# A change to a kernel

A Trainium2 kernel in raw Bass. Each change is traced through the code before it is run; then its result is given, and at the end why.

## The inputs

From the reference program:

~~~python
D_MODEL = 1024
BATCH = 1
SEQ = 1024
DEPTH = 1
MIX_WIDTH = D_MODEL
DA_HEADS = 4
DA_QK_DIM = 64
DA_V_DIM = 2 * DA_QK_DIM
DA_WIDTH = DA_HEADS * DA_V_DIM
Q_BLOCK = 128
ML_HEADS = 4
ML_QK_DIM = 64
ML_V_DIM = 128
ML_WIDTH = ML_HEADS * ML_V_DIM
ML_CONV = 4
ML_CHUNK = 64
FORGET_BIAS_LO = 3.0
FORGET_BIAS_HI = 6.0
REL_BUCKETS = 32
REL_MAX_DIST = 128
N_EXPERTS = 32
TOP_K = 4
D_FF = D_MODEL
SWIGLU_LIMIT = 7.0
SWIGLU_ALPHA = 1.702
MOE_BLOCK = 128
NORM_EPS = 1e-5
DA_Q_COLS = DA_HEADS * 2 * DA_QK_DIM
DA_K_COLS = DA_HEADS * 2 * DA_QK_DIM
DA_V_COLS = DA_WIDTH
ML_Q_COLS = ML_HEADS * ML_QK_DIM
ML_K_COLS = ML_HEADS * ML_QK_DIM
ML_V_COLS = ML_WIDTH
ML_O_COLS = ML_WIDTH
ML_GATE_COLS = 2 * ML_HEADS
IN_COLS = DA_Q_COLS + DA_K_COLS + DA_V_COLS + ML_Q_COLS + ML_K_COLS + ML_V_COLS + ML_O_COLS + ML_GATE_COLS
kernel_name = "hymba_diffattn_mlstm_moe_block"
_drawn_inputs = setup_inputs
def setup_inputs(seed: int = 0) -> dict:
    key = jax.random.key(seed)
    ks = jax.random.split(key, 24)
    def nrm(k, shape, s):
        return s * jax.random.normal(k, shape, jnp.float32)
    forget_b = jnp.linspace(FORGET_BIAS_LO, FORGET_BIAS_HI, ML_HEADS, dtype=jnp.float32)[None] + nrm(ks[10], (DEPTH, ML_HEADS), 0.1)
    input_b = nrm(ks[11], (DEPTH, ML_HEADS), 0.1)
    return {
        "x": jax.random.normal(ks[0], (BATCH, SEQ, D_MODEL), jnp.float32),
        "norm_attn_g": 1.0 + nrm(ks[1], (DEPTH, D_MODEL), 0.02),
        "w_in": nrm(ks[2], (DEPTH, D_MODEL, IN_COLS), D_MODEL ** -0.5),
        "rel_bias_table": nrm(ks[3], (REL_BUCKETS, DA_HEADS), 0.5),
        "lambda_q1": nrm(ks[4], (DEPTH, DA_QK_DIM), 0.1),
        "lambda_k1": nrm(ks[5], (DEPTH, DA_QK_DIM), 0.1),
        "lambda_q2": nrm(ks[6], (DEPTH, DA_QK_DIM), 0.1),
        "lambda_k2": nrm(ks[7], (DEPTH, DA_QK_DIM), 0.1),
        "diff_norm_g": 1.0 + nrm(ks[8], (DEPTH, DA_WIDTH), 0.02),
        "mlstm_conv_w": nrm(ks[9], (DEPTH, ML_CONV, ML_Q_COLS + ML_K_COLS), 0.5),
        "mlstm_conv_b": nrm(ks[12], (DEPTH, ML_Q_COLS + ML_K_COLS), 0.02),
        "mlstm_gate_b": jnp.concatenate([input_b, forget_b], axis=-1),
        "mlstm_o_b": nrm(ks[13], (DEPTH, ML_WIDTH), 0.1),
        "mlstm_norm_g": 1.0 + nrm(ks[14], (DEPTH, ML_WIDTH), 0.02),
        "w_out": nrm(ks[15], (DEPTH, MIX_WIDTH, D_MODEL), MIX_WIDTH ** -0.5),
        "norm_ffn_g": 1.0 + nrm(ks[16], (DEPTH, D_MODEL), 0.02),
        "router_w": nrm(ks[17], (DEPTH, D_MODEL, N_EXPERTS), D_MODEL ** -0.5),
        "router_b": nrm(ks[18], (DEPTH, N_EXPERTS), 0.01),
        "expert_w_gu": nrm(ks[19], (DEPTH, N_EXPERTS, D_MODEL, 2 * D_FF), D_MODEL ** -0.5),
        "expert_b_gu": nrm(ks[20], (DEPTH, N_EXPERTS, 2 * D_FF), 0.01),
        "expert_w_down": nrm(ks[21], (DEPTH, N_EXPERTS, D_FF, D_MODEL), D_FF ** -0.5),
        "expert_b_down": nrm(ks[22], (DEPTH, N_EXPERTS, D_MODEL), 0.01),
        "final_norm_g": 1.0 + nrm(ks[23], (D_MODEL,), 0.02),
    }
def setup_inputs(seed=0):
    import zlib
    import numpy as np
    out = dict(_drawn_inputs(seed))
    spreads = {}
    factors = {'expert_b_gu': 8.0, 'expert_b_down': 8.0, 'final_norm_g': 2.91}
    for name, (base, spread) in spreads.items():
        noise = np.random.default_rng([zlib.crc32(name.encode()), seed]).standard_normal(out[name].shape)
        drawn = base * np.exp(spread * noise) if base else spread * noise
        out[name] = __import__('jax').numpy.asarray(drawn.astype(out[name].dtype))
    for name, factor in factors.items():
        out[name] = (out[name] * factor).astype(out[name].dtype)
    return out
~~~

## The kernel

This version passes the check below. Parts that the changes do not touch are left out, as marked.

~~~python
import math
from contextlib import ExitStack
import numpy as np
import concourse.bass as bass
from concourse import mybir
F32 = mybir.dt.float32
I32 = mybir.dt.int32
U32 = mybir.dt.uint32
ALU = mybir.AluOpType
ACT = mybir.ActivationFunctionType
AX = mybir.AxisListType.X
P = 128
SEQ = 1024
D = 1024
NT = SEQ // P
KD = D // P
HALF = 512
DAH, DQ, DV = 4, 64, 128
MLH = 4
# ... lines 20 to 24 left out
N_EXP, TOP_K, D_FF = 32, 4, 1024
NF = D_FF // P
LIMIT, ALPHA = 7.0, 1.702
ITEM = 256
LISTS = SEQ // P
# ... lines 30 to 36 stand in the diff
def bucket_rows():
    rel = np.arange(SEQ - 1, -1, -1)
    exact = REL_BUCKETS // 2
    large = exact + (np.log(np.maximum(rel, 1).astype(np.float32) / exact) / math.log(REL_MAX_DIST / exact)
# ... lines 41 to 43 left out
class Steps:
    def __init__(self, eng, sem):
        self.eng, self.sem, self.n, self.base = eng, sem, 0, 0
    def do(self, ins):
        self.n += 1
        ins.then_inc(self.sem, 1)
        self.eng.wait_ge(self.sem, self.base + self.n)
def build(nc, x, norm_attn_g, w_in, rel_bias_table, lambda_q1, lambda_k1, lambda_q2, lambda_k2,
# ... lines 52 to 58 left out
    w_gu = expert_w_gu.rearrange("l e (k p) (h f) -> (l e) h p k f", p=P, h=2)
    w_down = expert_w_down.rearrange("l e (k p) n -> (l e) p k n", p=P)
    strip_dram = nc.dram_tensor("strip_dram", [DAH, STRIP + 1], F32).ap()
    h2_dram = nc.dram_tensor("h2_dram", [SEQ, D], F32).ap()
    y_dram = nc.dram_tensor("y_dram", [SEQ * TOP_K, D], F32).ap()
    list_dram = nc.dram_tensor("list_dram", [P * N_EXP * LISTS, 1], I32).ap()
    with ExitStack() as ctx:
        def sb(name, shape, dt=F32):
            return ctx.enter_context(nc.sbuf_tensor(name, shape, dt))
        def sem(name):
            return ctx.enter_context(nc.semaphore(name))
        PS = ctx.enter_context(nc.psum_tensor("PS", [P, 8, HALF], F32))
        def bank(b):
            return PS[:, b, :]
        def banks2(b):
            return PS[:, b:b + 2, :].rearrange("p b n -> p (b n)")
        unit = [sb(f"unit{i}", [P, 4128 if i == 0 else 4096]) for i in range(6)]
        pairA, pairB = sb("pairA", [P, 8192]), sb("pairB", [P, 8192])
        unit10, unit11 = sb("unit10", [P, 4096]), sb("unit11", [P, 4096])
        scratch = sb("scratch", [P, 1024])
        def kn(t, k=KD):
            return t.rearrange("p (k n) -> p k n", k=k)
# ... lines 81 to 111 left out
        prob = [[u[:, 0:1024], u[:, 1024:2048]] for u in (unit[3], unit10)]
        prob.append([u[:, 3072:4096] for u in (unit[3], unit10)])
        probT = kn(unit[3][:, 2048:3072], 2)
        da_o = kn(unit10[:, 2048:2560], DAH)
        da_sq = kn(unit10[:, 2560:3072], DAH)
        mixT = kn(pairA[:, :])
        w_o = [kn(unit[5][:, :], 4), kn(unit[2][:, :], 4)]
        x1 = kn(pairB[:, :])
        h2 = kn(unit10[:, 0:2048], 2)
        h2T = [kn(unit10[:, 2048 + 1024 * i:3072 + 1024 * i]) for i in range(2)]
# ... lines 122 to 124 left out
        b_down = pairA[:, 6144:7168]
        g_allT = kn(pairA[:, 7168:8192])
        n_flags = ROUNDS * N_EXP
        flag, pos, pos2, val_c, packed = (unit10[0:1, n_flags * i:n_flags * (i + 1)] for i in range(5))
        eq = kn(unit10[0:1, 1024:1024 + MAX_EXTRA * n_flags], MAX_EXTRA)
# ... lines 130 to 145 stand in the diff
        out_sb = kn(unit11[:, 1024:4096], 3)
        ident, ones, before = sb("ident", [P, P]), sb("ones", [P, P]), sb("before", [P, P])
        vec = sb("vec", [P, V_ROWS])
# ... lines 149 to 156 left out
        rw = sb("rw", [P, KD, N_EXP])
# ... lines 158 to 170 left out
        cur_x, cur_y = sb("cur_x", [P, 2], I32), sb("cur_y", [P, 2], I32)
        b_gu = sb("b_gu", [P, N_EXP, 2 * NF])
        cur_b = sb("cur_b", [P, 2 * NF])
# ... lines 174 to 176 left out
        x_in = [sem(f"x_in{t}") for t in range(NT)]
        group_in = [sem(f"group_in{g}") for g in range(6)]
        (small_in, consts, vec_ps, vec_ready, strip_ps, strip_row_ready, strip_out, strip_in, mean_sq,
         rstd_ready, x_scaled, x_turned, hT_ready, proj_done, proj_evac, conv_done, sig_done, qk_done,
         log_f_part, em_in, em_ready, cols_ps, cols_ready, wide_ps, wide_ready,
         dve_step, act_step, pool_step) = (sem(n) for n in (
# ... lines 183 to 187 left out
        (ml_s_done, ml_e_ready, ml_d_ready, ml_w_ready, ml_h_done, ml_h_read, ml_norm_ready, ml_turned,
         ml_mixed, da_logits, da_max, da_exp, da_a_ready, da_aT_ps, da_aT_ready, da_o_done, da_o_read,
         da_norm_ready, da_turned, da_mixed, w_out_in0, w_out_in1) = (sem(n) for n in (
# ... lines 191 to 194 left out
        x_again_in = [sem(f"x_again_in{i}") for i in range(2)]
        h2_out = [sem(f"h2_out{i}") for i in range(2)]
        (out_proj_done, x1_ready, h2_ready, h2_turned, h2T_ready, logits_done, top_ready, gate_exp,
         chosen_ready, pos_ps, place_read, where_ready, list_clear, list_out, list_in, g_turned,
         g_allT_ready, down_bias_done, x1_full, b_gu_turned, b_gu_ready, b_down_in, items_ready,
         x_idx_ready, row_ids) = (sem(n) for n in (
             "out_proj_done", "x1_ready", "h2_ready", "h2_turned", "h2T_ready", "logits_done", "top_ready",
# ... lines 202 to 217 stand in the diff
            ml_squared, da_squared, sum_squared = (sem(n) for n in (
            "ident_ready", "table_in", "gate_w_in", "lambda_in", "router_in", "squared",
            "gain_rows_in", "bias_clear", "ml_divided", "ml_squared", "da_squared",
            "sum_squared"))
        y_back = [sem(f"y_back{i}") for i in range(4)]
        out_sent = [sem(f"out_sent{i}") for i in range(3)]
        def wide(ap, n):
            return ap.unsqueeze(len(ap.shape)).broadcast_to(list(ap.shape) + [n])
# ... lines 226 to 247 left out
        def _(sp):
            first_col = [1536, 0, 512, 1024, 2048, 2560]
            def load_group(g):
                c = first_col[g]
                sp.dma_start(group_w[g], w_in_k[:, :, c:c + HALF]).then_inc(group_in[g], 16)
# ... lines 253 to 270 left out
            shifted = bass.AP(strip_dram.tensor, 0, [[1, P], [STRIP + 1, DAH], [1, SEQ]])
            sp.dma_start(strip, shifted).then_inc(strip_in, 16)
            sp.wait_ge(proj_done, after_group[MO])
# ... lines 274 to 291 stand in the diff
            for t in range(NT):
                sp.wait_ge(h2_ready, t + 1)
# ... lines 294 to 314 stand in the diff
            last = sp.value_load(n_items[0:1, 0:1], min_val=N_EXP, max_val=ITEMS)
# ... lines 316 to 322 stand in the diff
                    sp.wait_ge(y_sum, t - 3)
                sp.dma_start(y_in[t % 4], y_dram[P * TOP_K * t:P * TOP_K * (t + 1), :]
                             .rearrange("(p c) d -> p c d", c=TOP_K)).then_inc(y_back[t % 4], 16)
# ... lines 326 to 328 left out
        def _(pool):
            step = Steps(pool, pool_step)
            pool.memset(gate_bias[:, :], 0.0).then_inc(gate_bias_clear, 1)
            step.do(pool.memset(ident[:, :], 0.0))
            pool.affine_select(out=ident[:, :], in_=ident[:, :], compare_op=ALU.not_equal, fill=1.0, base=0,
# ... lines 334 to 371 left out
            def to_lists(t):
                pool.wait_ge(where_ready, t + 1)
                pool.sem_inc(pool_waited, 1)
                for c in range(TOP_K):
                    pool.indirect_dma_start(
                        out=list_dram, out_offset=bass.IndirectOffsetOnAxis(ap=where[:, t, c:c + 1], axis=0),
                        in_=row_id[:, t, c:c + 1], in_offset=None).then_inc(list_out, 16)
# ... lines 379 to 389 left out
            pool.iota(val_c, pattern=[[2, ROUNDS], [LISTS, N_EXP]], base=2, channel_multiplier=0,
                      allow_small_or_imprecise_dtypes=True).then_inc(item_iotas, 1)
            pool.iota(order, pattern=[[1, MAX_EXTRA], [0, ROUNDS * N_EXP]], base=1, channel_multiplier=0,
                      allow_small_or_imprecise_dtypes=True).then_inc(item_iotas, 1)
            to_lists(NT - 1)
            last_x, last_y = pool.to_reg(SEQ - 1), pool.to_reg(SEQ * TOP_K - 1)
            def gather(i):
                for b in range(2):
                    pool.indirect_dma_start(
                        out=xg[:, b, :], out_offset=None, in_=h2_dram,
                        in_offset=bass.IndirectOffsetOnAxis(ap=cur_x[:, b:b + 1], axis=0),
                        bounds_check=last_x, oob_is_err=False).then_inc(xg_in, 16)
            pool.wait_ge(out_proj_done, NT)
            pool.wait_ge(cur_x_ready, 1)
            pool.sem_inc(pool_waited, 1)
# ... lines 405 to 426 stand in the diff
                                   ALU.pow).then_inc(rstd_ready, 1)
            pool.wait_ge(xg_in, 32 * last + 32)
        @block.tensor
        def _(pe):
            pe.wait_ge(ident_ready, 1)
            def turn_x(t):
# ... lines 433 to 435 left out
                for k in range(KD):
                    ins = pe.transpose(bank(4 + 2 * (t % 2) + k // 4)[:, P * (k % 4):P * (k % 4) + P],
                                       x_raw[:, t, P * k:P * k + P], ident[:, :])
# ... lines 439 to 463 left out
            pe.transpose(bank(0)[:, 0:KD], vec_rows[V_GA:V_GA + KD, :], ident[0:KD, 0:KD]).then_inc(vec_ps, 1)
# ... lines 465 to 472 left out
            pe.transpose(bank(5)[:, 0:V_ROWS], vec_rows, ident[0:V_ROWS, 0:V_ROWS]).then_inc(vec_ps, 1)
# ... lines 474 to 530 left out
            pe.wait_ge(v_ones, 1)
# ... lines 532 to 593 left out
            def out_project(t):
# ... lines 595 to 606 left out
                ins.then_inc(out_proj_done, 1)
# ... lines 608 to 641 left out
            for t in range(NT):
# ... lines 643 to 645 left out
                if t == NT - 2:
                    pe.wait_ge(b_gu_in, 16)
# ... lines 648 to 656 left out
            for t in range(NT):
                ins = pe.transpose(bank(4 + t // 4)[0:N_EXP, P * (t % 4):P * (t % 4) + P], g_all[:, t, :],
                                   ident[:, :])
# ... lines 660 to 664 left out
            for t in range(NT):
                if t >= 2:
                    pe.wait_ge(x1_full, t - 1)
                for half in range(2):
                    ins = pe.matmul(bank(2 * (t % 2) + half), g_allT[:, t, :],
                                    b_down[:, HALF * half:HALF * half + HALF], start=True, stop=True)
                ins.then_inc(down_bias_done, 1)
            def turn_rows(i):
                pe.wait_ge(xg_in, 32 * i + 32)
# ... lines 674 to 680 stand in the diff
                if len(widths) == 1:
                    body(widths[0])
                    return
                mid = len(widths) // 2
                with pe.If(n <= widths[mid - 1]):
# ... lines 686 to 695 stand in the diff
            pe.load(n_next, item_n[0:1, 0:1])
# ... lines 697 to 741 stand in the diff
            def square_x(t):
                act.wait_ge(x_in[t], 16)
                if t >= 2:
# ... lines 745 to 747 left out
            act.dma_start(vec_rows[V_GA:V_GA + KD, :], norm_attn_g.rearrange("l (k p) -> (l k) p", p=P)) \
# ... lines 749 to 751 left out
            for ap, row, n in ((norm_ffn_g, V_GF, 8), (diff_norm_g, V_GD, 4),
# ... lines 753 to 765 left out
            def take_strip():
                for half in range(2):
                    act.wait_ge(strip_ps, half + 1)
                    act.activation(strip_row[:, HALF * half:HALF * half + HALF], bank(6 + half)[0:DAH, :],
                                   ACT.Copy).then_inc(strip_row_ready, 1)
            for o, (kind, a, b) in enumerate(outs):
# ... lines 772 to 777 left out
                elif kind == GATE:
                    ins = act.activation(gate_rows[0:36, cols], bank(o % 4)[0:36, :], ACT.Identity,
                                         bias=gate_bias[0:36, :])
# ... lines 781 to 793 left out
                else:
                    act.wait_ge(vec_ready, 2)
                    ins = act.activation(o_gate[:, b, cols], bank(o % 4), ACT.Sigmoid,
                                         bias=vec[:, V_OB + b:V_OB + b + 1])
# ... lines 798 to 800 left out
                if o + 1 == after_group[GATE]:
# ... lines 802 to 804 left out
                    act.activation(row_a, row_a, ACT.Ln, bias=ones[0:MLH, 0:1]).then_inc(log_f_part, 1)
                if o + 1 == after_group[Q]:
                    for m in range(4):
                        act.wait_ge(conv_done, m + 1)
                        act.activation(ml_sig[:, m, :], ml_qk[:, m, :], ACT.Sigmoid).then_inc(sig_done, 1)
                if o + 1 == after_group[K]:
# ... lines 811 to 813 left out
                    for n in range(8):
                        act.wait_ge(wide_ps, n + 1)
                        act.activation(m_wide[:, n // 2, HALF * (n % 2):HALF * (n % 2) + HALF], bank(6 + n % 2),
                                       ACT.Copy).then_inc(wide_ready, 1)
            for n in range(8):
                act.wait_ge(strip_flipped, n + 1)
                act.activation(strip[:, n // 2, HALF * (n % 2):HALF * (n % 2) + HALF], bank(6 + n % 2),
                               ACT.Copy).then_inc(strip_ready, 1)
            act.wait_ge(lam_ready, 1)
            act.activation(lam[:, 2:4], lam[:, 0:2], ACT.Exp).then_inc(lam_exp, 1)
# ... lines 824 to 828 left out
            for u, (t, h, js) in enumerate(ml_units):
                if u >= 3:
                    act.wait_ge(ml_w_ready, u - 2)
                for n, j in enumerate(js):
                    if j == t:
                        act.wait_ge(ml_e_ready, MLH * t + h + 1)
                        src, bias = ml_e[:, (MLH * t + h) % 2, :], 0.0
# ... lines 836 to 852 left out
            for u in range(len(da_units) + 2):
                for js in (da_groups[u - 2] if u >= 2 else ()):
                    act.wait_ge(da_aT_ps, g + 1)
                    w = P * len(js)
                    act.activation(probT[:, g % 2, 0:w], bank(4 + g % 2)[:, 0:w], ACT.Copy).then_inc(da_aT_ready, 1)
# ... lines 858 to 862 left out
                if u % DAH == 1 and u > DAH:
# ... lines 864 to 867 left out
                    act.activation(da_o, kn(bank(6), DAH), ACT.Copy).then_inc(da_o_read, 1)
# ... lines 869 to 872 left out
            for t in range(NT):
                act.wait_ge(top_ready, t + 1)
                act.activation(gate[:, t, :], top8[:, 0:TOP_K], ACT.Exp, bias=small[:, 16:17],
                               accum_out=small[:, 17:18]).then_inc(gate_exp, 1)
            act.wait_ge(g_turned, 1)
            act.wait_ge(bias_clear, 1)
# ... lines 879 to 910 stand in the diff
                    if t >= 2:
                        act.wait_ge(sum_squared, t - 1)
                    act.activation(sum_squares[:, t % 2, :], x1[:, t, :], ACT.Square,
                                   accum_out=ssq[:, t:t + 1]).then_inc(sum_squared, 1)
                if t:
                    act.wait_ge(out_ready, t)
                    act.dma_start(out_rows[t - 1], out_sb[:, (t - 1) % 3, :]).then_inc(out_sent[(t - 1) % 3], 16)
        @block.vector
        def _(dve):
            step = Steps(dve, dve_step)
            def mean_square(t):
                dve.wait_ge(squared, t + 1)
                dve.tensor_scalar(ssq[:, t:t + 1], ssq[:, t:t + 1], 1.0 / D, EPS, ALU.mult, ALU.add).then_inc(mean_sq, 1)
# ... lines 924 to 929 left out
            for t in range(NT):
                if t + 1 < NT:
                    scale_x(t + 1)
                if t == 0:
                    dve.wait_ge(vec_ps, 1)
                    dve.tensor_copy(vec[:, 0:KD], bank(0)[:, 0:KD]).then_inc(vec_ready, 1)
# ... lines 936 to 945 left out
            dve.tensor_copy(vec[:, KD:V_ROWS], bank(5)[:, KD:V_ROWS]).then_inc(vec_ready, 1)
# ... lines 947 to 951 left out
            dve.tensor_scalar(gd_scaled[:, :], vec[:, V_GD:V_GD + 4], 1.0 - LAM_INIT, None,
                              ALU.mult).then_inc(lam_ready, 1)
# ... lines 954 to 967 left out
            dve.tensor_tensor(row_b, row_b, row_a, ALU.add).then_inc(em_in, 1)
# ... lines 969 to 989 left out
            dve.memset(ml_v[:, :, :, DV:DV + 1], 1.0).then_inc(v_ones, 1)
            step.do(dve.tensor_tensor(o_gate, o_gate, wide(vec[:, V_GM:V_GM + 4], SEQ), ALU.mult))
            dve.wait_ge(lam_exp, 1)
            step.do(dve.tensor_tensor(lam[:, 0:1], lam[:, 3:4], lam[:, 2:3], ALU.subtract))
            step.do(dve.tensor_scalar(lam[:, 1:2], lam[:, 0:1], -LAM_INIT, None, ALU.add))
            def head_mean_square(squared_heads, tiles):
                dve.wait_ge(squared_heads, MLH * tiles)
                dve.tensor_scalar(small[:, 0:4], small[:, 0:4], 1.0 / DV, EPS, ALU.mult, ALU.add).then_inc(mean_sq, 1)
# ... lines 998 to 1008 left out
            def ml_divide(t):
                if t:
                    dve.wait_ge(ml_turned, t)
                dve.tensor_tensor(ml_hr, ml_h[:, :, 0:DV], wide(small[:, 24:28], DV), ALU.mult).then_inc(ml_divided, 1)
            def ml_mean(t):
                head_mean_square(ml_squared, t + 1)
            def ml_norm(t):
                dve.wait_ge(rstd_ready, NT + t + 1)
                dve.tensor_tensor(ml_hr, ml_hr, wide(small[:, 4:8], DV), ALU.mult).then_inc(ml_norm_ready, 1)
# ... lines 1018 to 1062 left out
            def da_combine(u):
# ... lines 1064 to 1073 left out
                dve.scalar_tensor_tensor(out=p0, in0=p0, scalar=small[:, 20:21], in1=p1, op0=ALU.mult,
                                         op1=ALU.add).then_inc(da_a_ready, 1)
            def da_mean(t):
                head_mean_square(da_squared, t + 1)
            def da_norm(t):
                dve.wait_ge(rstd_ready, 2 * NT + t + 1)
                dve.tensor_tensor(da_o, da_o, wide(small[:, 4:8], DV), ALU.mult).then_inc(da_norm_ready, 1)
# ... lines 1081 to 1107 left out
            def residual(t):
                dve.wait_ge(out_proj_done, t + 1)
                dve.wait_ge(x_again_in[t % 2], 16 * (t // 2 + 1))
                dve.tensor_tensor(x1[:, t, :], banks2(2 * (t % 2)), x_again[:, t % 2, :], ALU.add).then_inc(x1_ready, 1)
# ... lines 1112 to 1116 left out
                dve.tensor_scalar(ssq[:, t:t + 1], ssq[:, t:t + 1], 1.0 / D, EPS, ALU.mult, ALU.add).then_inc(mean_sq, 1)
                dve.wait_ge(rstd_ready, 3 * NT + t + 1)
                dve.tensor_scalar(h2[:, t % 2, :], x1[:, t, :], rstd[:, t:t + 1], None, ALU.mult).then_inc(h2_ready, 1)
                for kb in range(2):
                    dve.wait_ge(h2_turned, 2 * t + kb + 1)
                    dve.tensor_tensor(h2T[t % 2][:, 4 * kb:4 * kb + 4, :], kn(bank(4 + kb), 4),
                                      wide(vec[:, V_GF + 4 * kb:V_GF + 4 * kb + 4], P), ALU.mult).then_inc(h2T_ready, 1)
# ... lines 1124 to 1147 left out
            def slots(t):
# ... lines 1149 to 1159 left out
                dve.scalar_tensor_tensor(out=where[:, t, :], in0=idxf[:, t, :], scalar=float(LISTS), in1=slot[:, t, :],
                                         op0=ALU.mult, op1=ALU.add).then_inc(where_ready, 1)
            def add_down_bias(t):
                dve.wait_ge(down_bias_done, t + 1)
                dve.tensor_tensor(x1[:, t, :], x1[:, t, :], banks2(2 * (t % 2)), ALU.add).then_inc(x1_full, 1)
            residual(0)
            for t in range(NT):
# ... lines 1167 to 1171 left out
                if t == NT - 1:
                    dve.memset(pairA[:, 6144:8192], 0.0).then_inc(bias_clear, 1)
# ... lines 1174 to 1179 left out
            dve.wait_ge(item_iotas, 2)
# ... lines 1181 to 1196 left out
            step.do(dve.tensor_reduce(got, eq, AX, ALU.add))
# ... lines 1198 to 1202 left out
            for tab in (item_e, item_col, item_n):
                dve.memset(tab[0:1, ITEMS:ITEMS + 1], 0)
            dve.tensor_scalar(item_n[0:1, extra], got_i[:, :], 8, None, ALU.logical_shift_right)
            step.do(dve.tensor_scalar(item_col[0:1, extra], got_i[:, :], 255, None, ALU.bitwise_and))
            dve.tensor_scalar(item_e[0:1, extra], item_col[0:1, extra], 3, None, ALU.logical_shift_right)
            dve.tensor_scalar(n_items[:, :], src[:, N - 1:N], float(N_EXP), None, ALU.add).then_inc(items_ready, 1)
            dve.wait_ge(list_in, 16)
# ... lines 1210 to 1215 stand in the diff
            last = dve.value_load(n_items[0:1, 0:1], min_val=N_EXP, max_val=ITEMS)
# ... lines 1217 to 1228 stand in the diff
                    step.base, step.n = start + per_item * i, 0
# ... lines 1230 to 1256 stand in the diff
                dve.wait_ge(sum_squared, t + 1)
                dve.tensor_scalar(ssq[:, t:t + 1], ssq[:, t:t + 1], 1.0 / D, EPS, ALU.mult, ALU.add).then_inc(mean_sq, 1)
            def tail_norm(t):
# ... lines 1260 to 1262 left out
                dve.scalar_tensor_tensor(out=out_sb[:, t % 3, :], in0=x1[:, t, :], scalar=rstd[:, t:t + 1],
                                         in1=gain_wide, op0=ALU.mult, op1=ALU.mult).then_inc(out_ready, 1)
            for t in range(NT):
                dve.wait_ge(y_back[t % 4], 16 * (t // 4 + 1))
                for c in range(TOP_K):
                    ins = dve.scalar_tensor_tensor(out=x1[:, t, :], in0=y_in[t % 4][:, c, :], scalar=gate[:, t, c:c + 1],
                                                   in1=x1[:, t, :], op0=ALU.mult, op1=ALU.add)
# ... lines 1270 to 1273 left out
                ins.then_inc(y_sum, 1)
# ... lines 1275 to 1295 left out
~~~

## The check

Each version is built for the chip and then run in the instruction-level simulator with its race detector on. The run must end, and the outputs must be finite and agree with the reference within bounds. A version can fail by a data race, a semaphore race, a deadlock, NaN or inf, wrong values, a read of memory that it has not written, or a refusal by the build. The simulator fills memory that was never written with NaN and refuses most reads of bytes that still belong to an earlier tile.

## Change 1, to the kernel above

~~~diff
--- before.py
+++ after.py
@@ -30,7 +30,8 @@
 MAX_EXTRA = 15
 ITEMS = N_EXP + MAX_EXTRA
 ROUNDS = SEQ // ITEM - 1
-WIDTHS = list(range(64, ITEM + 1, 8))
+WIDTHS = [128, 144, 168, 192, ITEM]
+SLOTS = 4
 NO_ROW = 1 << 20
 V_GA, V_GF, V_GD, V_GM, V_CW, V_CB, V_OB, V_ROWS = 0, 8, 16, 20, 24, 40, 44, 48
 LAM_INIT = 0.8 - 0.6 * math.exp(-0.3 * 0)
@@ -130,16 +131,15 @@
         order = kn(unit11[0:1, 2048:2048 + MAX_EXTRA * n_flags], MAX_EXTRA)
         got = unit11[0:1, 3584:3584 + MAX_EXTRA]
         xg = kn(pairA[:, 0:2048], 2)
-        xT = kn(pairA[:, 2048:4096])
-        actT = kn(pairA[:, 4096:6144])
+        xa = kn(pairA[:, 2048:6144], 2 * KD)
+        xT, actT = xa[:, 0:KD, :], xa[:, KD:2 * KD, :]
         y_rows = kn(pairA[:, 6144:8192], 2)
-        gu_w = [unit[i][:, 0:4096].rearrange("p (h k f) -> p h k f", h=2, k=KD) for i in range(4)]
-        down_w = [kn(unit[4 + c // 2][:, 2048 * (c % 2):2048 * (c % 2) + 2048]) for c in range(4)]
+        slot_w = [kn(unit[s // 2][:, 2048 * (s % 2):2048 * (s % 2) + 2048]) for s in range(SLOTS)]
         yT = kn(unit10[:, 2048:4096])
-        glu_t = kn(unit10[:, 0:512], 2)
-        glu_s = kn(unit10[:, 512:1024], 2)
-        lin_b = kn(unit10[:, 1024:1536], 2)
-        lin_c = kn(unit10[:, 1536:2048], 2)
+        glu_t = kn(unit[2][:, 0:1024], 2)
+        glu_s = kn(unit[2][:, 1024:2048], 2)
+        lin_b = kn(unit[2][:, 2048:3072], 2)
+        lin_c = kn(unit[2][:, 3072:4096], 2)
         y_in = [unit[i][:, 0:4096].rearrange("p (c d) -> p c d", c=TOP_K) for i in range(4)]
         gain_wide = unit11[:, 0:1024]
         sum_squares = kn(unit10[:, 0:2048], 2)
@@ -202,16 +202,16 @@
              "gate_exp", "chosen_ready", "pos_ps", "place_read", "where_ready", "list_clear", "list_out",
              "list_in", "g_turned", "g_allT_ready", "down_bias_done", "x1_full", "b_gu_turned",
              "b_gu_ready", "b_down_in", "items_ready", "x_idx_ready", "row_ids"))
-        gu_in = [sem(f"gu_in{c}") for c in range(4)]
-        down_in = [sem(f"down_in{c}") for c in range(4)]
-        (cur_x_ready, cur_y_ready, cur_b_ready, xg_in, xT_ps, xT_evac, gu_done, glu_read, lin_read,
-         sig_ready, act_ready, yT_ps, yT_evac, y_ps, y_evac, y_out, gain_in, y_sum, out_ready) = (
+        slot_in = [sem(f"slot_in{s}") for s in range(SLOTS)]
+        slab_done = [sem(f"slab_done{s}") for s in range(SLOTS)]
+        bank_read = [sem(f"bank_read{s}") for s in range(SLOTS)]
+        (cur_x_ready, cur_y_ready, cur_b_ready, xg_in, xT_ps, rhs_ready, sig_ready, y_ps, y_evac, y_out,
+         gain_in, y_sum, out_ready) = (
             sem(n) for n in (
-                "cur_x_ready", "cur_y_ready", "cur_b_ready", "xg_in", "xT_ps", "xT_evac", "gu_done",
-                "glu_read", "lin_read", "sig_ready", "act_ready", "yT_ps", "yT_evac", "y_ps", "y_evac", "y_out",
-                "gain_in", "y_sum", "out_ready"))
-        lam_ready, lam_exp, item_iotas, tail_step, b_gu_in, v_ones = (sem(n) for n in (
-            "lam_ready", "lam_exp", "item_iotas", "tail_step", "b_gu_in", "v_ones"))
+                "cur_x_ready", "cur_y_ready", "cur_b_ready", "xg_in", "xT_ps", "rhs_ready", "sig_ready",
+                "y_ps", "y_evac", "y_out", "gain_in", "y_sum", "out_ready"))
+        lam_ready, lam_exp, item_iotas, tail_step, b_gu_in, v_ones, yT_clear, pe_turned = (sem(n) for n in (
+            "lam_ready", "lam_exp", "item_iotas", "tail_step", "b_gu_in", "v_ones", "yT_clear", "pe_turned"))
         gate_bias_clear, pool_waited, y_sent, strip_flipped, strip_ready = (sem(n) for n in (
             "gate_bias_clear", "pool_waited", "y_sent", "strip_flipped", "strip_ready"))
         ident_ready, table_in, gate_w_in, lam_in_sem, router_in, squared, gain_rows_in, bias_clear, ml_divided, \
@@ -274,18 +274,19 @@
             sp.dma_start(w_o[0], w_out_k[:, 0:4, :]).then_inc(w_out_in0, 16)
             sp.wait_ge(ml_h_done, len(ml_units))
             sp.dma_start(w_o[1], w_out_k[:, 4:8, :]).then_inc(w_out_in1, 16)
-            def load_gu(c, e):
-                for h in range(2):
-                    sp.dma_start(gu_w[c][:, h], w_gu[e, h, :, :, 256 * c:256 * c + 256]).then_inc(gu_in[c], 16)
-            def load_down(c, e):
-                sp.dma_start(down_w[c], w_down[e, :, :, 256 * c:256 * c + 256]).then_inc(down_in[c], 16)
-            load_gu(0, 0)
+            def load_slab(p, s, e):
+                if p < 2:
+                    c = 2 * p + s // 2
+                    slab = w_gu[e, s % 2, :, :, 256 * c:256 * c + 256]
+                else:
+                    slab = w_down[e, :, :, 256 * s:256 * s + 256]
+                sp.dma_start(slot_w[s], slab).then_inc(slot_in[s], 16)
+            load_slab(0, 0, 0)
+            load_slab(0, 1, 0)
             sp.wait_ge(ml_mixed, NT)
-            load_gu(1, 0)
+            load_slab(0, 2, 0)
+            load_slab(0, 3, 0)
             sp.wait_ge(da_mixed, NT)
-            load_gu(3, 0)
-            load_down(0, 0)
-            load_down(1, 0)
             for t in range(2):
                 sp.dma_start(x_again[:, t, :], x_rows[t]).then_inc(x_again_in[t], 16)
             sp.dma_start(b_gu_rows, expert_b_gu.rearrange("l e f -> (l e) f")).then_inc(b_gu_in, 16)
@@ -294,21 +295,19 @@
                 sp.dma_start(h2_dram[P * t:P * t + P, :], h2[:, t % 2, :]).then_inc(h2_out[t % 2], 16)
                 if t + 2 < NT:
                     sp.dma_start(x_again[:, t % 2, :], x_rows[t + 2]).then_inc(x_again_in[t % 2], 16)
-            sp.wait_ge(out_proj_done, NT)
-            load_gu(2, 0)
-            load_down(2, 0)
-            load_down(3, 0)
             sp.wait_ge(bias_clear, 1)
             sp.dma_start(b_down[0:N_EXP, :], expert_b_down.rearrange("l e d -> (l e) d")).then_inc(b_down_in, 16)
             sp.wait_ge(list_out, 16 * NT * TOP_K)
             sp.dma_start(y_idx[:, :], list_dram.rearrange("(p c) o -> p (c o)", p=P)).then_inc(list_in, 16)
             def item_weights(i, e):
-                for c in range(4):
-                    sp.wait_ge(gu_done, 8 * (i - 1) + 2 * c + 2)
-                    load_gu(c, e)
-                for c in range(4):
-                    sp.wait_ge(yT_ps, 8 * (i - 1) + 2 * c + 3)
-                    load_down(c, e)
+                for p in range(3):
+                    for s in range(SLOTS):
+                        sp.wait_ge(slab_done[s], 3 * i + p)
+                        load_slab(p, s, e)
+            for p in range(1, 3):
+                for s in range(SLOTS):
+                    sp.wait_ge(slab_done[s], p)
+                    load_slab(p, s, 0)
             with sp.Fori(1, N_EXP) as i:
                 item_weights(i, i)
             sp.wait_ge(items_ready, 1)
@@ -316,7 +315,7 @@
             with sp.Fori(N_EXP, ITEMS) as i:
                 with sp.If(i < last):
                     item_weights(i, sp.value_load(item_e[0:1, bass.ds(i, 1)], min_val=0, max_val=N_EXP - 1))
-            sp.wait_ge(y_sent, last + 1)
+            sp.wait_ge(y_sent, last + 2)
             sp.dma_start(gain_wide, final_norm_g.partition_broadcast(P)).then_inc(gain_in, 16)
             for t in range(NT):
                 if t >= 4:
@@ -405,22 +404,25 @@
             gather(0)
             pool.wait_ge(items_ready, 1)
             last = pool.value_load(n_items[0:1, 0:1], min_val=N_EXP, max_val=ITEMS)
+            def scatter(i):
+                pool.wait_ge(cur_y_ready, i + 1)
+                pool.wait_ge(y_evac, 4 * i + 4)
+                pool.sem_inc(pool_waited, 1)
+                for b in range(2):
+                    pool.indirect_dma_start(
+                        out=y_dram, out_offset=bass.IndirectOffsetOnAxis(ap=cur_y[:, b:b + 1], axis=0),
+                        in_=y_rows[:, b, :], in_offset=None,
+                        bounds_check=last_y, oob_is_err=False).then_inc(y_out, 16)
+                pool.wait_ge(y_out, 32 * i + 32)
+                pool.sem_inc(y_sent, 1)
             with pool.Fori(0, ITEMS) as i:
                 with pool.If(i < last):
                     pool.wait_ge(cur_x_ready, i + 2)
                     pool.wait_ge(xT_ps, 4 * i + 4)
                     pool.sem_inc(pool_waited, 1)
                     gather(i + 1)
-                    pool.wait_ge(cur_y_ready, i + 1)
-                    pool.wait_ge(y_evac, 4 * i + 5)
-                    pool.sem_inc(pool_waited, 1)
-                    for b in range(2):
-                        pool.indirect_dma_start(
-                            out=y_dram, out_offset=bass.IndirectOffsetOnAxis(ap=cur_y[:, b:b + 1], axis=0),
-                            in_=y_rows[:, b, :], in_offset=None,
-                            bounds_check=last_y, oob_is_err=False).then_inc(y_out, 16)
-                    pool.wait_ge(y_out, 32 * i + 32)
-                    pool.sem_inc(y_sent, 1)
+                    scatter(i)
+            scatter(last)
             for t in range(NT):
                 pool.wait_ge(mean_sq, 4 * NT + t + 1)
                 pool.tensor_tensor(rstd[:, t:t + 1], ssq[:, t:t + 1], neg_half[:, 0:1],
@@ -674,7 +676,7 @@
                 for q in range(4):
                     for k in range(2):
                         for b in range(2):
-                            ins = pe.transpose(bank(2 + q)[:, 256 * k + P * b:256 * k + P * b + P],
+                            ins = pe.transpose(bank(4 + q)[:, 256 * k + P * b:256 * k + P * b + P],
                                                xg[:, b, P * (2 * q + k):P * (2 * q + k) + P], ident[:, :])
                     ins.then_inc(xT_ps, 1)
             def by_width(n, widths, body):
@@ -686,10 +688,15 @@
                     by_width(n, widths[:mid], body)
                 with pe.Else():
                     by_width(n, widths[mid:], body)
+            def turn_y():
+                for q in range(4):
+                    for m in range(4):
+                        ins = pe.transpose(bank(4 + q)[:, P * m:P * m + P],
+                                           yT[:, 4 * (q % 2) + m, P * (q // 2):P * (q // 2) + P], ident[:, :])
+                    ins.then_inc(y_ps, 1)
             pe.wait_ge(x1_full, NT)
             turn_rows(0)
-            pe.sem_inc(yT_ps, 1)
-            pe.sem_inc(y_ps, 1)
+            pe.wait_ge(yT_clear, 1)
             pe.wait_ge(items_ready, 1)
             last = pe.value_load(n_items[0:1, 0:1], min_val=N_EXP, max_val=ITEMS)
             n_next = pe.alloc_register("n_next")
@@ -697,45 +704,39 @@
             with pe.Fori(0, ITEMS) as i:
                 with pe.If(i < last):
                     n = pe.snap(n_next, min_val=0, max_val=SEQ)
-                    pe.wait_ge(xT_evac, 4 * i + 4)
-                    def gate_up(w):
-                        for j in range(NF):
-                            if j % 2 == 0:
-                                pe.wait_ge(gu_in[j // 2], 32 * i + 32)
-                            pe.wait_ge(glu_read, 8 * i + j + 1)
-                            for h in range(2):
-                                for k in range(KD):
-                                    ins = pe.matmul(bank(j % 2)[:, 256 * h:256 * h + w],
-                                                    gu_w[j // 2][:, h, k, P * (j % 2):P * (j % 2) + P],
-                                                    xT[:, k, 0:w], start=(k == 0), stop=(k == KD - 1))
-                            ins.then_inc(gu_done, 1)
-                    def down(w):
-                        pe.wait_ge(act_ready, 8 * i + 2 + NF - 2)
-                        for m in range(KD):
-                            if m % 2 == 0:
-                                pe.wait_ge(down_in[m // 2], 16 * i + 16)
-                            pe.wait_ge(yT_evac, 8 * i + m + 1)
-                            for k in range(NF):
-                                if m == 0 and k >= NF - 2:
-                                    pe.wait_ge(act_ready, 8 * i + 2 + k + 1)
-                                ins = pe.matmul(bank(6 + m % 2)[:, 0:w],
-                                                down_w[m // 2][:, k, P * (m % 2):P * (m % 2) + P],
-                                                actT[:, k, 0:w], start=(k == 0), stop=(k == NF - 1))
-                            ins.then_inc(yT_ps, 1)
-                    def item(w):
-                        gate_up(w)
-                        pe.wait_ge(y_evac, 4 * i + 1)
-                        turn_rows(i + 1)
-                        down(w)
-                    by_width(n, WIDTHS, item)
+                    with pe.Fori(0, 3) as p:
+                        is_down = pe.snap(p >> 1, min_val=0, max_val=1)
+                        landed = pe.snap(48 * i + 16 * p + 16, min_val=16, max_val=48 * ITEMS)
+                        drained = pe.snap(3 * i + p + 1, min_val=1, max_val=3 * ITEMS)
+                        first_six = pe.snap(8 * i + 4 + 3 * is_down, min_val=4, max_val=8 * ITEMS)
+                        all_eight = pe.snap(8 * i + 4 + 4 * is_down, min_val=4, max_val=8 * ITEMS)
+                        rhs = [pe.snap(KD * is_down + k, min_val=k, max_val=KD + k) for k in range(KD)]
+                        def four_slabs(w):
+                            pe.wait_ge(rhs_ready, first_six)
+                            for s in range(SLOTS):
+                                pe.wait_ge(slot_in[s], landed)
+                                pe.wait_ge(bank_read[s], drained)
+                                for j in range(2):
+                                    for k in range(KD):
+                                        if s == 0 and j == 0 and k == 6:
+                                            pe.wait_ge(rhs_ready, all_eight)
+                                        ins = pe.matmul(bank(s)[:, ITEM * j:ITEM * j + w],
+                                                        slot_w[s][:, k, P * j:P * j + P],
+                                                        xa[:, bass.ds(rhs[k], 1), 0:w].rearrange("p o n -> p (o n)"),
+                                                        start=(k == 0), stop=(k == KD - 1))
+                                ins.then_inc(slab_done[s], 1)
+                        by_width(n, WIDTHS, four_slabs)
+                        with pe.If(p < 1):
+                            turn_y()
+                        with pe.Else():
+                            with pe.If(p < 2):
+                                pe.wait_ge(y_evac, 4 * i + 4)
+                                turn_rows(i + 1)
+                            pe.sem_inc(pe_turned, 1)
                     pe.load(n_next, item_n[0:1, bass.ds(i + 1, 1)])
-                    pe.wait_ge(xT_evac, 4 * i + 8)
-                    for q in range(4):
-                        pe.wait_ge(yT_evac, 8 * i + 6 + 4 * (q % 2))
-                        for m in range(4):
-                            ins = pe.transpose(bank(2 + q)[:, P * m:P * m + P],
-                                               yT[:, 4 * (q % 2) + m, P * (q // 2):P * (q // 2) + P], ident[:, :])
-                        ins.then_inc(y_ps, 1)
+            for s in range(SLOTS):
+                pe.wait_ge(bank_read[s], 3 * last + 1)
+            turn_y()
         @block.scalar
         def _(act):
             step = Steps(act, act_step)
@@ -879,32 +880,37 @@
             for b in range(2):
                 act.activation(g_allT[0:N_EXP, 4 * b:4 * b + 4, :], kn(bank(4 + b)[0:N_EXP, :], 4),
                                ACT.Copy).then_inc(g_allT_ready, 1)
-            act.sem_inc(yT_evac, 2)
-            act.sem_inc(y_evac, 1)
-            act.sem_inc(lin_read, 2)
             act.sem_inc(y_sent, 1)
+            for s in range(SLOTS):
+                act.sem_inc(bank_read[s], 1)
+            def take_y(i):
+                act.wait_ge(y_sent, i + 1)
+                for q in range(4):
+                    act.wait_ge(y_ps, 4 * i + q + 1)
+                    act.activation(y_rows[:, q // 2, HALF * (q % 2):HALF * (q % 2) + HALF], bank(4 + q),
+                                   ACT.Copy).then_inc(y_evac, 1)
             act.wait_ge(items_ready, 1)
             last = act.value_load(n_items[0:1, 0:1], min_val=N_EXP, max_val=ITEMS)
             with act.Fori(0, ITEMS) as i:
                 with act.If(i < last):
                     act.wait_ge(cur_b_ready, i + 1)
-                    for j in range(NF):
-                        act.wait_ge(gu_done, 8 * i + j + 1)
-                        act.wait_ge(act_ready, 8 * i + j + 1)
-                        act.activation(lin_b[:, j % 2, :], bank(j % 2)[:, 256:512], ACT.Identity,
-                                       bias=cur_b[:, NF + j:NF + j + 1]).then_inc(lin_read, 1)
-                        act.wait_ge(glu_read, 8 * i + j + 3)
-                        act.activation(glu_s[:, j % 2, :], glu_t[:, j % 2, :], ACT.Sigmoid,
+                    for c in range(4):
+                        gate_slot, up_slot = 2 * (c % 2), 2 * (c % 2) + 1
+                        act.wait_ge(bank_read[gate_slot], 3 * i + c // 2 + 2)
+                        act.activation(glu_s[:, c % 2, :], glu_t[:, c % 2, :], ACT.Sigmoid,
                                        scale=ALPHA).then_inc(sig_ready, 1)
-                    act.wait_ge(y_ps, 4 * i + 1)
-                    for m in range(KD):
-                        act.wait_ge(yT_ps, 8 * i + m + 2)
-                        act.activation(yT[:, m, :], bank(6 + m % 2)[:, 0:ITEM], ACT.Copy).then_inc(yT_evac, 1)
-                    act.wait_ge(y_sent, i + 1)
-                    for q in range(4):
-                        act.wait_ge(y_ps, 4 * i + q + 2)
-                        act.activation(y_rows[:, q // 2, HALF * (q % 2):HALF * (q % 2) + HALF], bank(2 + q),
-                                       ACT.Copy).then_inc(y_evac, 1)
+                        act.wait_ge(slab_done[up_slot], 3 * i + c // 2 + 1)
+                        for j in range(2):
+                            ins = act.activation(lin_b[:, c % 2, ITEM * j:ITEM * j + ITEM],
+                                                 bank(up_slot)[:, ITEM * j:ITEM * j + ITEM], ACT.Identity,
+                                                 bias=cur_b[:, NF + 2 * c + j:NF + 2 * c + j + 1])
+                        ins.then_inc(bank_read[up_slot], 1)
+                        if c == 1:
+                            take_y(i)
+                    for s in range(SLOTS):
+                        act.wait_ge(slab_done[s], 3 * i + 3)
+                        act.activation(yT[:, 2 * s:2 * s + 2, :], kn(bank(s), 2), ACT.Copy).then_inc(bank_read[s], 1)
+            take_y(last)
             for t in range(NT + 1):
                 if t < NT:
                     act.wait_ge(y_sum, t + 1)
@@ -1210,6 +1216,8 @@
             dve.tensor_scalar(x_idx[:, :], y_idx[:, :], 2, None, ALU.logical_shift_right).then_inc(x_idx_ready, 1)
             dve.wait_ge(x_idx_ready, 1)
             dve.tensor_copy(cur_x[:, :], x_idx[:, 0:2]).then_inc(cur_x_ready, 1)
+            dve.memset(cur_y[:, :], NO_ROW).then_inc(cur_y_ready, 1)
+            dve.memset(yT, 0.0).then_inc(yT_clear, 1)
             for t in range(NT):
                 add_down_bias(t)
             dve.wait_ge(items_ready, 1)
@@ -1217,12 +1225,10 @@
             def take_xT(i):
                 for q in range(4):
                     dve.wait_ge(xT_ps, 4 * i + q + 1)
-                    dve.tensor_tensor(xT[:, 2 * q:2 * q + 2, :], kn(bank(2 + q), 2),
-                                      wide(vec[:, V_GF + 2 * q:V_GF + 2 * q + 2], ITEM), ALU.mult).then_inc(xT_evac, 1)
+                    dve.tensor_tensor(xT[:, 2 * q:2 * q + 2, :], kn(bank(4 + q), 2),
+                                      wide(vec[:, V_GF + 2 * q:V_GF + 2 * q + 2], ITEM), ALU.mult).then_inc(rhs_ready, 1)
             take_xT(0)
-            dve.sem_inc(glu_read, 2)
-            dve.sem_inc(act_ready, 2)
-            per_item = NF * 2
+            per_item = 2 * 4
             start = step.n
             with dve.Fori(0, ITEMS) as i:
                 with dve.If(i < last):
@@ -1230,27 +1236,31 @@
                     e = dve.value_load(item_e[0:1, bass.ds(i, 1)], min_val=0, max_val=N_EXP - 1)
                     col = dve.value_load(item_col[0:1, bass.ds(i, 1)], min_val=0, max_val=N_EXP * LISTS - 2)
                     nxt = dve.value_load(item_col[0:1, bass.ds(i + 1, 1)], min_val=0, max_val=N_EXP * LISTS - 2)
-                    dve.wait_ge(lin_read, 8 * i + 2)
                     dve.tensor_copy(cur_b[:, :], b_gu[:, bass.ds(e, 1), :]).then_inc(cur_b_ready, 1)
                     dve.wait_ge(xg_in, 32 * i + 32)
                     dve.tensor_copy(cur_x[:, :], x_idx[:, bass.ds(nxt, 2)]).then_inc(cur_x_ready, 1)
                     dve.wait_ge(cur_b_ready, i + 1)
-                    dve.wait_ge(yT_ps, 8 * i + 1)
-                    for j in range(NF):
-                        dve.wait_ge(lin_read, 8 * i + j + 3)
-                        dve.tensor_scalar(glu_t[:, j % 2, :], bank(j % 2)[:, 0:256], cur_b[:, j:j + 1], LIMIT,
-                                          ALU.add, ALU.min).then_inc(glu_read, 1)
-                        step.do(dve.tensor_scalar(lin_c[:, j % 2, :], lin_b[:, j % 2, :], LIMIT, -LIMIT,
+                    for c in range(4):
+                        gate_slot, up_slot = 2 * (c % 2), 2 * (c % 2) + 1
+                        dve.wait_ge(slab_done[gate_slot], 3 * i + c // 2 + 1)
+                        for j in range(2):
+                            ins = dve.tensor_scalar(glu_t[:, c % 2, ITEM * j:ITEM * j + ITEM],
+                                                    bank(gate_slot)[:, ITEM * j:ITEM * j + ITEM],
+                                                    cur_b[:, 2 * c + j:2 * c + j + 1], LIMIT, ALU.add, ALU.min)
+                        ins.then_inc(bank_read[gate_slot], 1)
+                        dve.wait_ge(sig_ready, 4 * i + c + 1)
+                        step.do(dve.tensor_tensor(glu_s[:, c % 2, :], glu_t[:, c % 2, :], glu_s[:, c % 2, :], ALU.mult))
+                        dve.wait_ge(bank_read[up_slot], 3 * i + c // 2 + 2)
+                        step.do(dve.tensor_scalar(lin_c[:, c % 2, :], lin_b[:, c % 2, :], LIMIT, -LIMIT,
                                                   ALU.min, ALU.max))
-                        dve.wait_ge(sig_ready, 8 * i + j + 1)
-                        step.do(dve.tensor_tensor(glu_s[:, j % 2, :], glu_t[:, j % 2, :], glu_s[:, j % 2, :], ALU.mult))
-                        dve.scalar_tensor_tensor(out=actT[:, j, :], in0=lin_c[:, j % 2, :], scalar=1.0,
-                                                 in1=glu_s[:, j % 2, :], op0=ALU.add, op1=ALU.mult).then_inc(act_ready, 1)
+                        dve.scalar_tensor_tensor(out=actT[:, 2 * c:2 * c + 2, :].rearrange("p j n -> p (j n)"),
+                                                 in0=lin_c[:, c % 2, :], scalar=1.0, in1=glu_s[:, c % 2, :],
+                                                 op0=ALU.add, op1=ALU.mult).then_inc(rhs_ready, 1)
                     take_xT(i + 1)
-                    dve.wait_ge(y_sent, i + 1)
+                    dve.wait_ge(y_sent, i + 2)
                     dve.tensor_copy(cur_y[:, :], y_idx[:, bass.ds(col, 2)]).then_inc(cur_y_ready, 1)
                     assert step.n == per_item
-            dve.wait_ge(y_sent, last + 1)
+            dve.wait_ge(y_sent, last + 2)
             dve.wait_ge(gain_in, 16)
             tail = Steps(dve, tail_step)
             def tail_mean(t):
~~~

### Trace

1. Hunks in order.
   - Constants: WIDTHS becomes five values; SLOTS=4.
   - Buffers: `xa` joins xT and actT (pairA 2048:6144). `slot_w` sits in unit[0] and unit[1]. glu_t, glu_s, lin_b and lin_c move to unit[2], 1024 columns each.
   - Semaphores: slot_in, slab_done, bank_read, rhs_ready, yT_clear and pe_turned come in; gu_in, down_in, gu_done, glu_read, lin_read, act_ready, xT_evac, yT_ps and yT_evac go.
   - SP: `load_slab`, three phases per item; the end wait is y_sent last+2.
   - Pool: `scatter` lags one item, with an extra `scatter(last)`.
   - PE: x transposes and `turn_y` use banks 4-7, slabs use banks 0-3, the phase loop is dynamic, and a tail `turn_y` is added.
   - ACT: seeds bank_read, adds `take_y`, and evacuates yT per bank.
   - DVE: memsets cur_y and yT, works on pairs of j, and waits y_sent i+2.

2. Do slab loads meet the right counts? slot_in[s] rises by 16 per slab. Item 0 gets phase 0 up front, then phases 1 and 2 behind slab_done[s] >= 1 and 2. Item i waits 3i+p. PE waits `landed` = 48i+16p+16: 16, 32, 48 for item 0; 240, 256, 272 for item 5. Each load follows the PE's last read of that slot, so no two loads share a count. The early loads into unit[0] and unit[1] stand behind the waits that the old loads of those units had. Slab mapping: s=0,1 carry gate and up of c=2p, s=2,3 those of c=2p+1, matching `gate_slot = 2*(c%2)`. This closes.

3. Are banks 0-3 handed over correctly? bank_read starts at 1. Item i, phase p needs 3i+p+1. DVE (gate) or ACT (up) adds one in phases 0 and 1, and ACT adds one in phase 2. For item 0: 1, 2, 3, and the next item's need of 4 is met after phase 2. ACT's phase 2 increment follows slab_done 3i+3, which follows PE's wait for the earlier counts, so mixed incrementers do not swap. Each increment sits on the second of two FIFO accesses.

4. Can a narrow width expose unwritten PSUM? With w=128, columns 128:256 of a half are read anyway. Before item 0, the down bias matmuls wrote banks 0-3 in full (`2 * (t % 2) + half`, 512 columns). The remainder is stale but finite, and its rows lie past n. The j=1 start clears bits and not the data of j=0, as the PSUM page of the Trainium skill states. Closed.

5. rhs_ready: take_xT(0) gives 4, and each item adds 4 activations and 4 xT parts. Phases 0 and 1 need 8i+4. Phase 2 needs 8i+7 for k up to 5 and 8i+8 from k=6; activation chunk c=3 supplies k=6,7. Does take_xT(i+1) overwrite xT too soon? It waits for xT_ps from turn_rows(i+1), after the phase 1 matmuls. actT for item i+1 is written after slab_done 3(i+1)+1, past the previous phase 2. Both hold.

6. Temporaries in unit[2]: w_o[1] was read by out_project, before x1_full and turn_rows(0). ACT's Sigmoid into glu_s follows DVE's gate read for c, which lies behind the multiply-add of c-2 on the FIFO. lin_b of c-2 was read in a completed step before that same gate read. cur_b loses its lin_read wait, but DVE's wait on bank_read[3] for c=3 of the previous item covers ACT's last bias read. Ordered.

7. Pool lag: cur_y_ready is 1 from the memset and i+2 after item i. scatter(i) needs i+1 and y_evac 4i+4. y_sent is 1 from ACT, then i+2 after scatter(i); DVE waits i+2 before rewriting cur_y, and take_y(i) waits i+1 before rewriting y_rows. scatter(0) has all indices NO_ROW, above last_y, so nothing lands. At the end y_sent is last+2, matching SP and DVE. No cyclic wait appears: PE phase 1 needs bank_read[3] 3i+2, which ACT increments before take_y(i), and turn_y(i) has no wait of its own.

8. yT: the memset precedes turn_y(0) through yT_clear. Later, ACT's evacuation precedes bank_read 3i+1, which PE waits for in phase 0. The earlier h2T occupant is read by PE for logits; the deciding DVE waits are left out. Placement in unit10 shows no printed conflict.

9. Banks 4-7, inside the loop. Phase 0 ends with turn_y(i), writing banks 4-7. Their previous reader is take_xT(i) on DVE. PE waited rhs_ready 8i+4 at the phase start, exactly its fourth increment, so that is ordered. Phase 1 ends with `pe.wait_ge(y_evac, 4 * i + 4)` before turn_rows(i+1), ordering it after ACT's take_y(i).

10. Banks 4-7, after the loop. Is the final turn_y ordered after take_xT(last)? Take last=32. In item 31, phase 1, PE runs turn_rows(32) into banks 4-7. DVE, after chunk c=3, runs take_xT(32): `kn(bank(4 + q), 2)` read, rhs_ready going 257 to 260. PE in phase 2 waits at most rhs_ready 8*31+8 = 256, the chunk c=3 increment, before those reads. It then leaves the loop and waits only `bank_read[s]` >= 3*32+1 = 97.

11. Could 97 imply the DVE reads? The 97th count of each slot is ACT's yT evacuation. ACT reached it after slab_done 96; its last waits on DVE are bank_read[gate] for c=3, before take_xT(32). The y_sent wait that ACT passed in item 31 concerns scatter(30). PE's y_evac wait 4*31+4 concerns take_y(31). The xT_ps wait points from PE to DVE, the wrong way. No path leads from rhs_ready 257..260 back to PE.

12. The final turn_y therefore writes `bank(4 + q)` while DVE's reads of the same banks have no ordering before it. The removed `pe.wait_ge(xT_evac, 4 * i + 8)` used to order exactly this pair. In time the reads probably finish during 64 matmuls of phase 2, so values may well be right, but nothing guarantees it. The Trainium skill's PSUM page asks for a semaphore guard by bank and quadrant between a TensorE write and a VectorE read.

13. Remaining places: `memset(cur_y, NO_ROW)` fits int32. pe_turned is never waited on. The new operands are SBUF moving operands with one register index and PSUM reads by ACT and DVE, legal engines. Unit sizes fit. Register pressure of the eight `rhs` values cannot be settled from the lines.

14. Weighing: slab, bank and item counts balance in the loop. The tail transpose lacks an ordering after take_xT(last) on every schedule, independent of inputs. A detector that follows semaphore ordering should report it as a PE write against a DVE read of PSUM banks 4-7. A build refusal over registers is a smaller possibility. The forecast is a data race.

Verdict before the run: it fails with a data race (chance of passing: 9 in 100).

### Result

The version failed with a data race.

~~~text
PsumBankConflict: PSUM bank conflict (core 0): PE WRITE(PS) and the earlier DVE READ(PS) both use PSUM bank 4, partitions 0-31, and nothing orders them: the earlier instruction is DVE instruction #1762 and engine PE is only synchronized with DVE instructions through #1761.
Prior Instruction I-6679 : DVE TensorTensor wait:S[xT_ps]>=R[DVE_tmp_6676] out=[dt.float32@pairA_set+2048:[[8192, 128], [1, 512]]] in=[dt.float32@PS_set+2048:[[4096, 128], [1, 512]], dt.float32@vec_set+8:[[48, 128], [1, 2], [0, 256]]] op=AluOpType.mult  update:S[rhs_ready]++1
Current Instruction I-3857 :  PE Matmult wait:S[bank_read3]>=R[PE_tmp_3851] out=[dt.float32@PS_set+2048:[[4096, 128], [1, 128]]] in=[dt.float32@ident_set:[[128, 128], [1, 128]], dt.float32@unit10_set+2048:[[4096, 128], [1, 128]]] start_tensor_calc=True stop_tensor_calc=True is_transpose=True tile_size=(128, 128) tile_position=(0, 0) 
~~~

## Trying a fix

Steps 10 to 12 found it: I-6679 (DVE #1762) is `take_xT(last)` reading bank 4, and I-3857 is the tail `turn_y`, behind only `bank_read3`. The tail needs the whole `rhs_ready` total, 4 + 8 * last; waiting there covers banks 4 to 7.

~~~diff
--- before.py
+++ after.py
@@ -737,4 +737,5 @@
             for s in range(SLOTS):
                 pe.wait_ge(bank_read[s], 3 * last + 1)
+            pe.wait_ge(rhs_ready, 8 * last + 4)
             turn_y()
         @block.scalar
~~~

The initial `take_xT(0)` gives 4 and every executed item adds 8, so the new wait is met exactly by the last read of bank 7. `take_xT(last)` depends on `turn_rows(last)`, already issued in phase 1, so no cycle forms. The loop ran before the report; the rest of the tail `turn_y`, `take_y(last)`, the final scatter and the output tail are what it could still hide, and their printed `y_sent` counts balance at last + 2. Chance of passing: 88 in 100.

The patched version passed the check.

The run confirms that the added `rhs_ready` wait closes the conflict and that the tail it could have hidden passes too; the patched version was not run on a chip. It is a cure: it covers all four reads, undoes no line of the change, and holds PE back once, after the loop. In the cause, "behind only `bank_read3`" is too narrow: the tail waits on `bank_read[s]` for all four slots.

## Why change 1 failed

The rule that decides the case is in the message, and the Trainium skill's PSUM page agrees: a TensorE write and a VectorE read must be ordered per bank and quadrant, whichever bytes they touch. Before the change, `pe.wait_ge(xT_evac, 4 * i + 8)` stood ahead of the transposes of yT. A chip is harmed if the accesses coincide; whether the 64 matmuls of phase 2 always outlast the four reads was not run.

The trace in hindsight. Steps 10 to 12 decided it.

Step 2 is false at "240, 256, 272 for item 5": `landed` = 48·5+16p+16 gives 256, 272, 288. The conclusion there stands.

Step 3 is false at "Each increment sits on the second of two FIFO accesses": in phase 2 one activation per bank carries it.

Step 8 rested on left-out lines for h2T. Step 13 left register pressure open; the build produced a program, which settles it. The patched version, equal but for one wait, passes the simulator's check on slabs, temporaries and the Pool lag. No second fault was named.

To carry over. When a software-pipelined loop leaves a copy of its first-phase work after the loop, check that each access of the copy is still ordered, by a wait of its own or through another chain, after the conflicting accesses that the phase's opening wait used to cover, here the last prefetch's reads of the shared PSUM banks.
